# A change to a kernel

A Trainium2 kernel in raw Bass. Each change is traced through the code before it is run; then its result is given, and at the end why.

## The inputs

From the reference program:

~~~python
D_MODEL = 1024
BATCH = 1
SEQ = 1024
DEPTH = 2
HEAD_DIM = 64
N_MIXERS = 4
HEADS_PER_MIXER = D_MODEL // (N_MIXERS * HEAD_DIM)
GROUP_WIDTH = HEADS_PER_MIXER * HEAD_DIM
MIX_WIDTH = N_MIXERS * GROUP_WIDTH
BLOCK = 128
NORM_EPS = 1e-6
MLA_Q_RANK = 192
MLA_KV_RANK = 128
MLA_NOPE = 32
MLA_ROPE = 32
MLA_V = HEAD_DIM
ROPE_BASE = 10000.0
DILATED_PAIRS = ((128, 1), (512, 4), (2048, 16))
DIL_ALIGN = BLOCK * 16
SWA_WINDOW = 128
SWA_KV_HEADS = 2
SWA_GROUP = HEADS_PER_MIXER // SWA_KV_HEADS
N_GROUPS = 4
EXPERTS_PER_GROUP = 8
N_EXPERTS = N_GROUPS * EXPERTS_PER_GROUP
TOP_K = 2
D_EXPERT = 256
EXPERT_BLOCK = 128
IN_SPLITS = (MLA_Q_RANK, MLA_KV_RANK, MLA_ROPE, 3 * GROUP_WIDTH, 3 * GROUP_WIDTH, HEADS_PER_MIXER, GROUP_WIDTH, 2 * SWA_KV_HEADS * HEAD_DIM)
IN_WIDTH = sum(IN_SPLITS)
kernel_name = 'hybrid_headgroup_mla_dilated_fox_swa_hmoe'
_drawn_inputs = setup_inputs
def setup_inputs(seed: int = 0) -> dict:
    key = jax.random.key(seed)
    ks = jax.random.split(key, 20)
    def nrm(k, shape, scale):
        return jax.random.normal(k, shape, jnp.float32) * scale
    def gain(k, shape):
        return 1.0 + 0.02 * jax.random.normal(k, shape, jnp.float32)
    H = HEADS_PER_MIXER
    return {
        'x': nrm(ks[0], (BATCH, SEQ, D_MODEL), 1.0),
        'norm1_g': gain(ks[1], (DEPTH, D_MODEL)),
        'w_in': nrm(ks[2], (DEPTH, D_MODEL, IN_WIDTH), D_MODEL ** -0.5),
        'mla_gcq': gain(ks[3], (DEPTH, MLA_Q_RANK)),
        'mla_gckv': gain(ks[4], (DEPTH, MLA_KV_RANK)),
        'mla_wuq': nrm(ks[5], (DEPTH, MLA_Q_RANK, H * (MLA_NOPE + MLA_ROPE)), MLA_Q_RANK ** -0.5),
        'mla_wukv': nrm(ks[6], (DEPTH, MLA_KV_RANK, H * (MLA_NOPE + MLA_V)), MLA_KV_RANK ** -0.5),
        'qk_gq': gain(ks[7], (DEPTH, N_MIXERS, HEAD_DIM)),
        'qk_gk': gain(ks[8], (DEPTH, N_MIXERS, HEAD_DIM)),
        'fox_bf': 2.0 + 0.5 * jax.random.normal(ks[9], (DEPTH, H), jnp.float32),
        'sink': nrm(ks[10], (DEPTH, H), 0.5),
        'w_o': nrm(ks[11], (DEPTH, MIX_WIDTH, D_MODEL), 0.5 * MIX_WIDTH ** -0.5),
        'norm2_g': gain(ks[12], (DEPTH, D_MODEL)),
        'w_rg': nrm(ks[13], (DEPTH, D_MODEL, N_GROUPS), D_MODEL ** -0.5),
        'b_rg': nrm(ks[14], (DEPTH, N_GROUPS), 0.01),
        'w_re': nrm(ks[15], (DEPTH, D_MODEL, N_EXPERTS), D_MODEL ** -0.5),
        'b_re': nrm(ks[16], (DEPTH, N_EXPERTS), 0.01),
        'w1': nrm(ks[17], (DEPTH, N_EXPERTS, D_MODEL, D_EXPERT), D_MODEL ** -0.5),
        'w3': nrm(ks[18], (DEPTH, N_EXPERTS, D_MODEL, D_EXPERT), D_MODEL ** -0.5),
        'w2': nrm(ks[19], (DEPTH, N_EXPERTS, D_EXPERT, D_MODEL), D_EXPERT ** -0.5),
    }
def setup_inputs(seed=0):
    import zlib
    import numpy as np
    out = dict(_drawn_inputs(seed))
    spreads = {}
    factors = {'norm1_g': 2.763,
     'mla_gcq': 6.918,
     'mla_gckv': 5.742,
     'qk_gq': 3.596,
     'qk_gk': 4.575,
     'sink': 8.0}
    for name, (base, spread) in spreads.items():
        noise = np.random.default_rng([zlib.crc32(name.encode()), seed]).standard_normal(out[name].shape)
        drawn = base * np.exp(spread * noise) if base else spread * noise
        out[name] = jnp.asarray(drawn.astype(out[name].dtype))
    for name, factor in factors.items():
        out[name] = (out[name] * factor).astype(out[name].dtype)
    return out
~~~

## The kernel

This version passes the check below. Parts that the changes do not touch are left out, as marked.

~~~python
import itertools
from contextlib import ExitStack
import concourse.bass as bass
from concourse import mybir
ALU = mybir.AluOpType
ACT = mybir.ActivationFunctionType
AX = mybir.AxisListType
F32 = mybir.dt.float32
I32 = mybir.dt.int32
U32 = mybir.dt.uint32
P = 128
EPS = 1e-6
NEG = -1e30
HD = 64
HEADS = 4
MIXERS = 4
# ... lines 17 to 25 left out
        self.sem, self.per_pass = sem, per_pass
    def at(self, done, k):
        return done * self.per_pass + k
def trunk(nc, ins, consts, scratch, out):
    x_in = ins["x"]
    _, SEQ, D = x_in.shape
    L = ins["w_o"].shape[0]
    NT = SEQ // P
    KT = D // P
# ... lines 35 to 47 left out
    with ctx:
# ... lines 49 to 58 left out
        ident, ones, upto, before = (fixed[:, n * P:(n + 1) * P] for n in range(4))
        iota = fixed[:, 4 * P:5 * P]
        after = itertools.accumulate((5 * P, NT * NROPE, 1, 2 * NT, 1, 1))
# ... lines 62 to 88 left out
        s.NT = NT
# ... lines 90 to 133 left out
        s.before = before
# ... lines 135 to 168 left out
        attend_sems = attend_signals(s)
# ... lines 170 to 176 left out
        s.attend_sems = attend_sems
# ... lines 178 to 180 left out
        for layer in range(L):
            with nc.Block() as block:
                project(nc, s, project_sems, layer, block)
                attend(nc, s, attend_sems, layer, block)
# ... lines 185 to 193 left out
def keep_busy(pe, s, bank, count, cols=512):
# ... lines 195 to 206 left out
def load_w_in(sp, s, g, layer, chunks=range(len(CHUNKS))):
# ... lines 208 to 213 left out
    NT = s.NT
# ... lines 215 to 255 left out
def load_y(sp, s, g, t):
# ... lines 257 to 259 left out
    for a, b, place in ((0, 768, outer), (768, 1024, inner)):
        sp.dma_start(place, rows[:, :, a:b]).then_inc(g.x[t % 2].sem, 16)
def project(nc, s, g, layer, block):
    P_, NT, KT = P, s.NT, s.KT
    D = s.D
    x_t = [s.r_tile[:, j * 1024:(j + 1) * 1024] for j in range(2)]
# ... lines 266 to 284 left out
    def blockfn(block):
        @block.sync
        def _(sp):
            def load_turned(t):
                sp.dma_start(uT_flat[t % 2], ins["x_turned"][t]).then_inc(g.ux[t % 2].sem, 16)
            if layer == 0:
# ... lines 291 to 293 left out
                sp.dma_start(x_t[1], s.x_f[P:2 * P]).then_inc(g.x[1].sem, 16)
# ... lines 295 to 300 left out
            for t in range(NT):
                j = t % 2
                if layer > 0:
                    sp.wait_ge(g.xa.sem, g.xa.at(layer - 1, 4 * (t + 1)))
                    sp.dma_start(s.out_f[t * P:(t + 1) * P], x_t[j]).then_inc(g.xs[j].sem, 16)
                if t + 2 < NT and layer == 0:
                    sp.wait_ge(g.x_sq.sem, g.x_sq.at(0, t + 1))
                    sp.dma_start(x_t[j], s.x_f[(t + 2) * P:(t + 3) * P]).then_inc(g.x[j].sem, 16)
                    sp.wait_ge(g.mm.sem, g.mm.at(0, 6 * (t + 1)))
                    load_turned(t + 2)
                elif t + 2 < NT:
# ... lines 312 to 316 left out
                    sp.dma_start(x_t[j], s.h_dram[(t + 2) * P:(t + 3) * P]).then_inc(g.x[j].sem, 16)
# ... lines 318 to 378 left out
        def _(act):
# ... lines 380 to 391 left out
            def tile(i, j, last):
                t = 2 * i + j
                def evac(c):
# ... lines 395 to 406 left out
                    if c == 4:
                        nc.scalar.activation(s.fg[:, t, :], bk[b][:, 384:388], ACT.Copy,
                                             scale=s.rx[:, j, 2:3]).then_inc(g.mo.sem, 1)
                    nc.scalar.activation(dst, bk[b][:, 0:(384 if c == 4 else CHUNKS[c])], ACT.Copy,
                                         scale=s.rx[:, j, 2:3]).then_inc(g.mo.sem, 1)
# ... lines 412 to 433 left out
                for n in range(3):
                    q = 64 if n == 1 else P
                    nc.scalar.activation(latT[j][0:q, n, :], bk[5][0:q, n * P:(n + 1) * P], ACT.Copy,
                                         scale=s.gain_lat[0:q, n:n + 1]).then_inc(g.lo.sem, 1)
# ... lines 438 to 451 left out
        def _(dve):
            dve.wait_ge(g.small.sem, g.small.at(layer, 16))
            nc.vector.memset(s.junk[:, 2:3], 0.0).then_inc(g.ao.sem, 1)
            def add_rows(i, j):
                t = 2 * i + j
                dve.wait_ge(g.x[j].sem, x_loads(s, layer, i))
                for n, (a, b, place) in enumerate(y_places(s, t)):
                    if n >= 2:
                        dve.wait_ge(g.xa.sem, g.xa.at(layer - 1, 4 * t + n - 1))
                    nc.vector.tensor_tensor(x_t[j][:, a:b], x_t[j][:, a:b], place, ALU.add).then_inc(g.xa.sem, 1)
# ... lines 462 to 545 left out
        def _(pool):
# ... lines 547 to 552 left out
            def scale(t, m):
                n = 8 if m < 3 else 6
                heads = pm[m][:, t, 0:HD * n].rearrange("p (h c) -> p h c", c=HD)
                nc.gpsimd.tensor_tensor(heads, heads, bcast(s.rs[:, t, 8 * m:8 * m + n].unsqueeze(2), [P, n, HD]),
                                        ALU.mult).then_inc(g.sc.sem, 1)
            def rotate(t):
# ... lines 559 to 563 left out
                x1, x2 = hv[:, :, 32:48], hv[:, :, 48:64]
# ... lines 565 to 571 left out
                nc.gpsimd.tensor_tensor(x2, rot[:, 2], rot[:, 3], ALU.add).then_inc(g.rope.sem, 1)
# ... lines 573 to 595 left out
PAIRS = MIXERS * HEADS // 2
MIXER_OF = (1, 0, 2, 3)
# ... lines 598 to 607 left out
        self.bank, self.at = bank, at
# ... lines 609 to 614 left out
        self.items, at = [], 0
# ... lines 616 to 620 left out
        self.both = any(x.nk > 512 for x in self.items)
        self.slot = i % 3
        self.groups = [(g, min(4, at - g)) for g in range(0, at, 4)]
def plan_steps(nt):
    steps = []
# ... lines 626 to 633 left out
def plan_ring(steps):
# ... lines 635 to 642 left out
    ring.append(("norm", (PAIRS - 1, 1), "a"))
# ... lines 644 to 653 left out
def heads_at(st):
    if st.pair + 1 == PAIRS:
# ... lines 656 to 659 left out
def attend_signals(s):
    sig = s.counted
    NT = s.NT
    steps = plan_steps(NT)
    ring = plan_ring(steps)
    n = len(steps)
# ... lines 666 to 669 left out
    g.lw = sig("earlier_keys_biased", sum(it.qb > 0 for st in steps if st.m == 2 for it in st.items))
# ... lines 671 to 673 left out
    g.wo = sig("w_o_loaded", 16)
    g.lg = sig("logits_done", n)
    g.mx = sig("logits_biased", sum(len(st.items) for st in steps))
    g.nf = sig("sink_floors", sum(len(st.items) for st in steps if st.window) // 2)
    g.ex = sig("weights_ready", sum(len(st.items) for st in steps))
# ... lines 679 to 684 left out
    g.rd = sig("denominators_inverted", 2 * PAIRS)
    g.dw = sig("denominators_stored", 16 * 2 * PAIRS)
    g.dr = [sig(f"denominators_spread{j}", 32 * PAIRS) for j in range(2)]
    g.cw = sig("gate_sums_stored", 16)
    g.cu = [sig(f"gate_sums_spread{h}", 16) for h in range(HEADS)]
    g.on = sig("heads_out", 2 * PAIRS)
    g.nm = sig("heads_normalised", 2 * PAIRS)
    return g
def attend(nc, s, g, layer, block):
    NT, SEQ = s.NT, s.SEQ
# ... lines 695 to 697 left out
    steps = plan_steps(NT)
    ring = plan_ring(steps)
    ring_at = {(kind, key): n for n, (kind, key, _) in enumerate(ring)}
# ... lines 701 to 706 left out
    def spread_to(n):
        if n >= 2 * PAIRS - 4:
# ... lines 709 to 730 left out
    def last_of(pair):
        return sum(st.pair <= pair for st in steps)
    def items_to(i):
        return sum(len(st.items) for st in steps[:i + 1])
    def step_of(pair, qb):
        return next(st for st in steps if st.pair == pair and qb in st.qbs)
# ... lines 737 to 740 left out
        sem = g.ra if who == "a" else g.rv
# ... lines 742 to 744 left out
    def groups_done(i, who):
        n = ring_at["w", (i, len(steps[i].groups) - 1)]
        return emptied(n, who)
    def spread_denominators(sp, pair, half):
# ... lines 749 to 753 left out
        if n >= 2:
            sp.wait_ge(g.nm.sem, g.nm.at(layer, n - 1))
# ... lines 756 to 758 left out
    def normalise(pool, pair, half):
# ... lines 760 to 763 left out
        nc.gpsimd.tensor_tensor(mine, mine, spread_to(n).rearrange("p (t n) -> p t n", n=P),
                                ALU.mult).then_inc(g.nm.sem, 1)
    s.spread_denominators, s.normalise = spread_denominators, normalise
    @block.sync
    def _(sp):
# ... lines 769 to 776 left out
        for st in steps:
# ... lines 778 to 783 left out
            if st.k == 0 and st.pair == 4:
                sp.wait_ge(g.pv.sem, g.pv.at(layer, last_of(3)))
                sp.dma_start(s.w_o, s.ins["w_o"][layer].rearrange("(k p) n -> p k n", p=P)).then_inc(g.wo.sem, 16)
# ... lines 787 to 798 left out
    def _(pe):
# ... lines 800 to 839 left out
        def logits(st):
# ... lines 841 to 847 left out
            for n, qb in enumerate(st.qbs):
# ... lines 849 to 867 left out
        def values(st):
# ... lines 869 to 873 left out
            for n, qb in enumerate(st.qbs):
# ... lines 875 to 890 left out
        for i in range(AHEAD):
            logits(steps[i])
        for st in steps:
            if st.i + AHEAD < len(steps):
                logits(steps[st.i + AHEAD])
            for n in range(len(st.groups)):
                transpose_weights(st, n)
            if st.i > 0:
                values(steps[st.i - 1])
# ... lines 900 to 907 left out
        values(steps[-1])
        turn_denominators(PAIRS - 1, 1)
    @block.gpsimd
    def _(pool):
# ... lines 912 to 918 left out
        for st in steps:
            for pair, half in norm_at(st):
                if 2 * pair + half < 2 * PAIRS - 2:
# ... lines 922 to 927 left out
    def _(act):
        act.wait_ge(gp.gq.sem, gp.gq.at(layer, 1))
        for q in (1, 3):
            a, half = q // 2, q % 2
            act.wait_ge(g.tp.sem, g.tp.at(layer, q + 1))
            nc.scalar.activation((qT, kT)[a][0][:, 512 * half:512 * half + 512], ring_bank("qk", (0, q)), ACT.Copy,
                                 scale=s.gain_qk[:, MIXERS * a + MIXER_OF[0]:MIXERS * a + MIXER_OF[0] + 1]).then_inc(
                                     g.ra.sem, 1)
        def forget_gates():
# ... lines 937 to 939 left out
            nc.scalar.activation(s.fox[:, 1], s.fox[:, 1], ACT.Exp, scale=-1.0).then_inc(g.fxa.sem, 1)
            act.wait_ge(g.fxa.sem, g.fxa.at(layer, 2))
            nc.scalar.activation(s.fox[:, 2], s.fox[:, 1], ACT.Ln, bias=s.ones[:, 0:1]).then_inc(g.fxa.sem, 1)
        def exponentials(st):
            x = st.pair % 2
            for n, it in enumerate(st.items):
# ... lines 946 to 951 left out
                nc.scalar.activation(p, p, ACT.Exp, bias=top, scale=-1.0,
# ... lines 953 to 985 left out
        for i in range(AHEAD):
            exponentials(steps[i])
        for st in steps:
            for n in range(0, len(st.groups), 2):
                weights_out(st, n)
                if n == 0 and st.i + AHEAD < len(steps):
                    exponentials(steps[st.i + AHEAD])
# ... lines 993 to 999 left out
        heads_done(PAIRS - 1, 1)
    @block.vector
    def _(dve):
# ... lines 1003 to 1009 left out
        def forget_and_max(st):
            x = st.pair % 2
            lower = [it for it in st.items if it.qb > 0]
            for it in lower:
                at, nk = 512 * it.bank, it.nk - P
                nc.vector.tensor_tensor_reduce(
                    out=weights[st.slot][:, it.at * P:it.at * P + nk],
                    in0=s.bank_pairs[it.j][:, at:at + nk], in1=cum_keys[x][it.j][:, 0:nk], scale=1.0, scalar=3e38,
                    op0=ALU.add, op1=ALU.min, accum_out=floor[:, x, it.j, it.qb:it.qb + 1]).then_inc(g.lw.sem, 1)
            if lower:
                done = sum(it.qb > 0 for sp_ in steps[:st.i + 1] if sp_.m == 2 for it in sp_.items)
                dve.wait_ge(g.lw.sem, g.lw.at(layer, done))
            for it in st.items:
                at, nk = 512 * it.bank, it.nk - P
                nc.vector.tensor_tensor_reduce(
                    out=weights[st.slot][:, it.at * P + nk:it.at * P + nk + P],
                    in0=s.bank_pairs[it.j][:, at + nk:at + nk + P], in1=cum_diag[x][it.j][:, nk:nk + P], scale=1.0,
                    scalar=floor[:, x, it.j, it.qb:it.qb + 1] if it.qb > 0 else 3e38,
                    op0=ALU.add, op1=ALU.min, accum_out=negmax[:, x, it.j, it.qb:it.qb + 1]).then_inc(g.mx.sem, 1)
        def bias_and_max(st):
# ... lines 1030 to 1039 left out
            if st.i >= 3:
                last = ring_at["w", (st.i - 3, len(steps[st.i - 3].groups) - 1)]
# ... lines 1042 to 1045 left out
            for n, it in enumerate(st.items):
                at = 512 * it.bank
                nc.vector.tensor_tensor_reduce(
                    out=weights[st.slot][:, it.at * P:(it.at + it.nb) * P],
                    in0=s.bank_pairs[it.j][:, at:at + it.nk], in1=tab(st, it), scale=1.0, scalar=3e38,
# ... lines 1051 to 1101 left out
        for i in range(AHEAD):
            bias_and_max(steps[i])
        for st in steps:
# ... lines 1105 to 1107 left out
            if st.i + AHEAD < len(steps):
                bias_and_max(steps[st.i + AHEAD])
# ... lines 1110 to 1117 left out
        invert(PAIRS - 1, 1)
# ... lines 1119 to 1130 left out
SETS = 7
# ... lines 1132 to 1136 left out
def plan_units(experts_n):
# ... lines 1138 to 1154 left out
    left_by = {r: max(n for n, u in enumerate(units) if r in u.ranks) for r in needed}
    place = {r: (c, 0) for c, r in enumerate(needed[:SETS])}
    first_loads, todo = [(c, r) for c, r in enumerate(needed[:SETS])], needed[SETS:]
    for n, u in enumerate(units):
        u.sets, u.loads = [place[r] for r in u.ranks], []
        for r in u.ranks:
            if left_by[r] == n and todo:
                c, use = place[r]
                place[todo[0]] = (c, use + 1)
# ... lines 1164 to 1167 left out
def route_signals(s):
    sig = s.counted
    NT, E = s.NT, s.E
# ... lines 1171 to 1174 left out
    g.wo = sig("output_projected", NT - 2 * SQUARES)
    g.tc = sig("weights_combined", 4)
    g.sc = sig("rows_combined", 4 * SQUARES)
    g.pp = sig("pair_products", 7 * SQUARES)
    g.fc = sig("first_products_copied", SQUARES)
    g.su = sig("pair_sums", SUMS * SQUARES)
# ... lines 1181 to 1191 left out
    g.pl = sig("place_steps", PLACE_STEPS * NT)
    g.tb = sig("slots_summed", NT)
    g.gd = sig("gate_differences", 2 * NT)
    g.ge = sig("gate_exps", 2 * NT)
# ... lines 1196 to 1240 left out
def weight_sets(s, last_layer):
    n13, n2 = s.KT * 2 * s.F, s.F // P * s.D
    n = n13 + n2
    at = s.KT * s.coff[-1] + s.KT * CHUNKS[-1] - 2 * n
# ... lines 1245 to 1248 left out
    tiles = whole(s.r_tile[:, s.NT * s.D - n:s.NT * s.D])
# ... lines 1250 to 1252 left out
    return [middle, low, split, after_w_o, beside, *((top, tiles) if last_layer else (tiles, top))]
def tiles_at_sets(s, last_layer):
    return range(s.NT if last_layer else s.F // P)
CHOICE_STEPS, PLACE_STEPS, GATE_STEPS, RANK_STEPS = 14, 6, 6, 8
SQUARES, SUMS = 3, 9
def route_experts(nc, s, g, layer):
    NT, KT, D, R, NG, E, F = s.NT, s.KT, s.D, s.R, s.NG, s.E, s.F
# ... lines 1260 to 1266 left out
    x_t = pair_of(8192, D)
    hT = [a.rearrange("p (k n) -> p k n", k=KT) for a in pair_of(10240, D)]
    squares = w[:, 21248:21248 + D]
    at = [12288]
# ... lines 1271 to 1279 left out
    both, upto_now = [take(E) for _ in range(2)], [take(E) for _ in range(2)]
# ... lines 1281 to 1298 left out
    h_t = [s.r_tile[:, t * D:(t + 1) * D] for t in range(NT)]
    mix = [a.rearrange("p (k n) -> p k n", k=KT) for a in h_t]
    half, wide = KT // 2, D // 2
    b11, b12, b21, b22 = (s.w_o[:, half * a:half * (a + 1), wide * b:wide * (b + 1)] for a in range(2) for b in range(2))
    at_top = s.KT * s.coff[-1] + s.KT * CHUNKS[-1] - 3 * half * wide
    combined = [s.r_win[:, at_top + half * wide * n:at_top + half * wide * (n + 1)] for n in range(3)]
    combined.append(s.extra[:, 0:half * wide])
    t1, t2, t3, n4 = (a.rearrange("p (k n) -> p k n", k=half) for a in combined)
# ... lines 1307 to 1313 stand in the diff
    xg = pair_of(8192, D)
    xT = hT
    sil, hid = pair_of(21248, F), pair_of(21248 + 2 * F, F)
# ... lines 1317 to 1329 left out
    def load_x(eng, t):
        src = s.x_f if layer == 0 else s.out_f
        if layer > 0:
            xs = s.project_sems.xs[t % 2]
            eng.wait_ge(xs.sem, xs.at(layer - 1, 16 * (t // 2 + 1)))
        eng.dma_start(x_t[t % 2], rows(src, t)).then_inc(g.x[t % 2].sem, 16)
    with nc.Block() as block:
        @block.sync
        def _(sp):
            load_x(sp, 0)
            load_x(sp, 1)
# ... lines 1341 to 1344 left out
            s.spread_denominators(sp, PAIRS - 1, 1)
            if layer == 0:
                sp.reg_mov(s.reloads, 0)
            with passes(sp):
# ... lines 1349 to 1351 left out
                def load_w13(c, e):
                    for n, name in enumerate(("w1", "w3")):
# ... lines 1354 to 1358 left out
                for c, e in first_loads[:AT_ONCE]:
                    if c == AFTER_W_O:
                        sp.wait_ge(g.h.sem, g.h.at(layer, NT))
                    if c == SPLIT:
                        sp.wait_ge(g.pp.sem, g.pp.at(layer, 7 * SQUARES))
# ... lines 1364 to 1369 left out
                for n, (c, e) in enumerate(ranked):
# ... lines 1371 to 1377 left out
                for n in range(U):
# ... lines 1379 to 1388 left out
                    if n == U - 2:
                        sp.wait_ge(g.ym.sem, g.ym.at(done, n))
                        for t in tiles_at_sets(s, last_layer):
                            sp.dma_start(h_t[t], rows(s.h_dram, t)).then_inc(g.hb.sem, 16)
# ... lines 1393 to 1402 left out
            if last_layer:
# ... lines 1404 to 1406 left out
                for t in range(NT):
                    sp.wait_ge(g.ad.sem, 2 * (t + 1))
                    sp.dma_start(rows(s.out_f, t), h_t[t]).then_inc(g.st.sem, 16)
                sp.wait_ge(g.st.sem, 16 * NT)
        @block.gpsimd
        def _(pool):
            def combine(p, first, last):
# ... lines 1414 to 1416 left out
                for n in range(first, last):
                    to, a, b, op, read_by = sums[n]
                    if p > 0:
# ... lines 1420 to 1426 stand in the diff
            combine(0, 0, 1)
            s.normalise(pool, PAIRS - 1, 0)
            combine(0, 1, 4)
            s.normalise(pool, PAIRS - 1, 1)
            for p in range(1, SQUARES):
# ... lines 1432 to 1463 left out
                next_round(pool)
        @block.tensor
# ... lines 1466 to 1475 stand in the diff
                if part == 7:
                    mm.then_inc(g.wo.sem, 1)
            def pair_part(p, part):
                n, k0 = part // 2, 2 * (part % 2)
                a11, a12, a21, a22 = quarters(p)
                rows, weights, bank = ((a11, b11, 0), (a12, b21, 1), (s3, t3, 2), (s2, t2, 3), (a22, n4, 1), (s1, t1, 2),
# ... lines 1482 to 1493 stand in the diff
                    if n in combined_rows:
                        pe.wait_ge(g.sc.sem, g.sc.at(layer, 4 * p + combined_rows[n]))
                    if n in combined_weights:
                        pe.wait_ge(g.tc.sem, g.tc.at(layer, combined_weights[n]))
                rows = rows.rearrange("p (k n) -> p k n", k=half)
                for k in range(k0, k0 + 2):
                    mm = pe.matmul(bk[bank][:, :], rows[:, k, :], weights[:, k, :], start=(k == 0),
                                   stop=(k == half - 1))
                if k0 == 2:
                    mm.then_inc(g.pp.sem, 1)
            def transpose_h(t):
                pe.wait_ge(g.h.sem, g.h.at(layer, t + 1))
                if t > 0:
                    pe.wait_ge(g.xo.sem, g.xo.at(layer, 2 * t))
                    pe.wait_ge(g.lc.sem, g.lc.at(layer, t))
                xs = h_t[t].rearrange("p (q k) -> p k q", k=KT)
                for k in range(KT):
                    mm = pe.transpose(bk[4 + k // 4][:, (k % 4) * P:(k % 4 + 1) * P], xs[:, k, :], s.ident[:, :])
                mm.then_inc(g.hT.sem, 1)
            def router_logits(t):
                pe.wait_ge(g.xo.sem, g.xo.at(layer, 2 * t + 2))
                if t == 0:
                    pe.wait_ge(g.wr.sem, g.wr.at(layer, 32))
                for k in range(KT):
                    part = HD * (k % 2)
                    mm = pe.matmul(bk[5][part:part + R, 0:P], w_r[:, k, :], hT[t % 2][:, k, :], start=(k < 2),
                                   stop=(k >= KT - 2))
                mm.then_inc(g.lt.sem, 1)
            def turn_logits(t):
                pe.wait_ge(g.lc.sem, g.lc.at(layer, t + 1))
                pe.matmul(bk[6][:, 0:R], turned[t % 2][0:HD + R, :], both_parts[0:HD + R, :], start=True,
                          stop=True).then_inc(g.lm.sem, 1)
            def count_pairs(t):
                j = t % 2
                pe.wait_ge(g.ch.sem, g.ch.at(layer, CHOICE_STEPS * (t + 1) - 1))
                if t > 0:
                    pe.wait_ge(g.pl.sem, g.pl.at(layer, PLACE_STEPS * t))
                pe.matmul(bk[6][:, 64:64 + E], s.before[:, :], both[j], start=True, stop=False)
                pe.matmul(bk[6][:, 64:64 + E], s.ones[:, :], upto_now[1 - j], start=False, stop=True).then_inc(
                    g.ps.sem, 1)
            def sum_slots(t):
                j, last = t % 2, t == NT - 1
                pe.wait_ge(g.pl.sem, g.pl.at(layer, PLACE_STEPS * (t + 1)))
                if not last:
                    pe.wait_ge(g.gv.sem, g.gv.at(layer, GATE_STEPS * (t + 1)))
                for k in range(2):
                    mm = pe.matmul(bk[7][:, 0:P], code[j][:, k, :], place1[j][:, k, :],
                                   start=False, stop=(last and k == 1))
                mm.then_inc(g.tb.sem, 1)
# ... lines 1543 to 1565 left out
                rank_slots(bk[6], 0, slice(2 * E, P), 0)
                return rank_slots(bk[6], 1, slice(2 * E, P), 1)
            pe.matmul(bk[7][:, 0:P], s.ident[:, :], bcast(s.junk[:, 0:1], [P, P]), start=True, stop=False)
# ... lines 1569 to 1619 stand in the diff
            project_part(t + 1, 6)
            sum_slots(t - 1)
            project_part(t + 1, 7)
            count_pairs(t)
# ... lines 1624 to 1626 left out
            router_logits(t + 1)
            turn_logits(t + 1)
            sum_slots(t)
            keep_busy(pe, s, bk[1], 2)
            count_pairs(t + 1)
# ... lines 1632 to 1638 left out
            sum_slots(NT - 1)
# ... lines 1640 to 1719 left out
        def _(act):
            if not last_layer:
                load_tables(act, s, s.project_sems, layer + 1)
# ... lines 1723 to 1731 stand in the diff
                nc.scalar.activation(s.rx[:, t % 2, 1:2], s.rx[:, t % 2, 0:1], ACT.Sqrt,
                                     bias=s.eps[:, 0:1]).then_inc(g.rt.sem, 1)
            def gate_exps(t):
                j = t % 2
                act.wait_ge(g.gd.sem, g.gd.at(layer, 2 * t + 2))
                nc.scalar.activation(eg[j], dg[j], ACT.Exp, accum_out=sums[j][:, 0:1]).then_inc(g.ge.sem, 1)
                nc.scalar.activation(sums[j][:, 1:2], sums[j][:, 3:4], ACT.Exp).then_inc(g.ge.sem, 1)
            def copy_turned(t):
                act.wait_ge(g.lt.sem, g.lt.at(layer, t + 1))
                if t >= 2:
                    act.wait_ge(g.lm.sem, g.lm.at(layer, t - 1))
                nc.scalar.activation(turned[t % 2][0:HD + R, :], bk[5][0:HD + R, 0:P], ACT.Copy).then_inc(g.lc.sem, 1)
            def copy_product(p):
                act.wait_ge(g.pp.sem, g.pp.at(layer, 7 * p + 1))
# ... lines 1746 to 1756 stand in the diff
                done = count(act)
                def first_half(n):
                    j, col = n % 2, units[n].col
# ... lines 1760 to 1762 left out
                    nc.scalar.activation(y_t[j][:, 0:512], bk[6][:, :], ACT.Copy,
                                         scale=slot_gates[:, col:col + 1]).then_inc(g.ya.sem, 1)
                act.wait_ge(g.sg.sem, g.sg.at(done, 1) + layer)
                for n in range(U):
                    j, col = n % 2, E + units[n].col
                    act.wait_ge(g.hm.sem, g.hm.at(done, n + 1))
                    nc.scalar.activation(sil[j], bk[2 + j][:, 0:F], ACT.Silu,
                                         scale=slot_gates[:, col:col + 1]).then_inc(g.sl.sem, 1)
# ... lines 1771 to 1776 left out
                next_round(act)
        @block.vector
        def _(dve):
# ... lines 1780 to 1792 stand in the diff
                    (x11, x11, u2, 1, 0), (h11, x11, bk[1], 2, 1), (x2, x2, twice(bk[2]), 3, 0),
                    (u2, u2, bk[3], 4, 0), (x12, x12, u2, 4, 4), (x2, x2, twice(u2), 4, 4),
# ... lines 1795 to 1803 stand in the diff
                    dve.wait_ge(g.sc.sem, g.sc.at(layer, 4 * p + 3))
                if earlier:
                    dve.wait_ge(g.su.sem, g.su.at(layer, SUMS * p + earlier))
                done = v.tensor_tensor(to, a, b, ALU.add)
                if n <= SUMS:
                    done.then_inc(g.su.sem, 1)
                else:
                    done.then_inc(g.h.sem, 2)
            def evac_hT(t):
                dve.wait_ge(g.hT.sem, g.hT.at(layer, t + 1))
                if t == 1:
                    normal = s.attend_sems.nm
                    dve.wait_ge(normal.sem, normal.at(layer, 2 * PAIRS))
                for half in range(2):
                    v.tensor_tensor(
# ... lines 1819 to 1824 stand in the diff
                j = t % 2
                n = [0]
                def step(ins):
                    n[0] += 1
                    ins.then_inc(g.ch.sem, 1)
                def link(ins):
                    step(ins)
                    dve.wait_ge(g.ch.sem, g.ch.at(layer, CHOICE_STEPS * t + n[0]))
                dve.wait_ge(g.r.sem, g.r.at(layer, t + 1))
                dve.wait_ge(g.lm.sem, g.lm.at(layer, t + 1))
                step(v.scalar_tensor_tensor(out=gl[:, t, 0:NG], in0=bk[6][:, 0:NG], scalar=rr[:, t, 0:1],
                                            in1=s.route_b[:, 0:NG], op0=ALU.mult, op1=ALU.add))
                link(v.scalar_tensor_tensor(out=lg[j], in0=bk[6][:, NG:R], scalar=rr[:, t, 0:1],
                                            in1=s.route_b[:, NG:R], op0=ALU.mult, op1=ALU.add))
                link(v.max(gm[:, t, :], gl[:, t, :]))
                link(v.max_index(gi[j], gm[:, t, :], gl[:, t, :]))
                link(v.tensor_copy(gif[j], gi[j][:, 0:1]))
                link(v.tensor_scalar(other[j], s.iota[:, 0:NG], gif[j], -1.0, ALU.is_equal, ALU.add))
                link(v.scalar_tensor_tensor(out=masked[j].rearrange("p (g e) -> p g e", g=NG),
                                            in0=bcast(other[j].unsqueeze(2), [P, NG, s.PER]), scalar=BIG,
                                            in1=lg[j].rearrange("p (g e) -> p g e", g=NG),
                                            op0=ALU.mult, op1=ALU.add))
                link(v.max(em[:, t, :], masked[j]))
                link(v.max_index(ei[j], em[:, t, :], masked[j]))
                link(v.tensor_copy(eif[:, t, :], ei[j][:, 0:2]))
                step(v.tensor_scalar(masks[j][:, 0, :], s.iota[:, 0:E], eif[:, t, 0:1], None, ALU.is_equal))
                link(v.tensor_scalar(masks[j][:, 1, :], s.iota[:, 0:E], eif[:, t, 1:2], None, ALU.is_equal))
                link(v.tensor_tensor(both[j], masks[j][:, 0, :], masks[j][:, 1, :], ALU.add))
                step(v.tensor_tensor(upto_now[j], upto_now[1 - j], both[j], ALU.add))
                assert n[0] == CHOICE_STEPS, n[0]
                step2 = v.tensor_tensor(dg[j], gl[:, t, 0:NG], bcast(gm[:, t, 0:1], [P, NG]), ALU.subtract)
                step2.then_inc(g.gd.sem, 1)
                v.tensor_tensor(sums[j][:, 3:4], em[:, t, 1:2], em[:, t, 0:1], ALU.subtract).then_inc(g.gd.sem, 1)
            def place(t):
                j = t % 2
                n = [0]
                def step(ins):
                    n[0] += 1
                    ins.then_inc(g.pl.sem, 1)
                def link(ins):
                    step(ins)
                    dve.wait_ge(g.pl.sem, g.pl.at(layer, PLACE_STEPS * t + n[0]))
                if t >= 2:
                    dve.wait_ge(g.tb.sem, g.tb.at(layer, t - 1))
                for k in range(2):
                    step(v.tensor_scalar(code[j][:, k, 0:E], masks[j][:, k, :], s.targets[:, 2 * t + k:2 * t + k + 1],
                                         None, ALU.mult))
                if t == NT - 1:
                    v.memset(code[j][:, :, 2 * E:P], 0.0)
                dve.wait_ge(g.ps.sem, g.ps.at(layer, t + 1))
                link(v.tensor_tensor(prod[j], masks[j], bcast(bk[6][:, 64:64 + E].unsqueeze(1), [P, 2, E]), ALU.mult))
                link(v.tensor_reduce(rel[:, t, :], prod[j], AX.X, ALU.add))
                step(v.tensor_scalar(place1[j][:, 0, :], s.iota, rel[:, t, 0:1], None, ALU.is_equal))
                step(v.tensor_scalar(place1[j][:, 1, :], s.iota, rel[:, t, 1:2], None, ALU.is_equal))
                assert n[0] == PLACE_STEPS, n[0]
            def weigh(t):
                j = t % 2
                n = [0]
                def step(ins):
                    n[0] += 1
                    ins.then_inc(g.gv.sem, 1)
                def link(ins):
                    step(ins)
                    dve.wait_ge(g.gv.sem, g.gv.at(layer, GATE_STEPS * t + n[0]))
                dve.wait_ge(g.ge.sem, g.ge.at(layer, 2 * t + 2))
                link(v.scalar_tensor_tensor(out=sums[j][:, 2:3], in0=sums[j][:, 1:2], scalar=1.0,
                                            in1=sums[j][:, 0:1], op0=ALU.add, op1=ALU.mult))
                link(v.reciprocal(gates[:, t, 0:1], sums[j][:, 2:3]))
                link(v.tensor_tensor(gates[:, t, 1:2], gates[:, t, 0:1], sums[j][:, 1:2], ALU.mult))
                for k in range(2):
                    step(v.tensor_scalar(code[j][:, k, 2 * E:3 * E], masks[j][:, k, :], gates[:, t, k:k + 1], None,
                                         ALU.mult))
                step(v.tensor_scalar(code[j][:, :, 3 * E:4 * E], masks[j], rr[:, t, 0:1], None, ALU.mult))
                assert n[0] == GATE_STEPS, n[0]
# ... lines 1899 to 1945 left out
            dve.wait_ge(s.attend_sems.wo.sem, s.attend_sems.wo.at(layer, 16))
            for n, (to, a, b) in enumerate(((t1, b12, b11), (t3, b22, b12), (t2, b22, t1), (n4, b21, t2))):
# ... lines 1948 to 1990 stand in the diff
            dve.wait_ge(g.tb.sem, g.tb.at(layer, NT))
            v.tensor_copy(slots_t[:, :], bk[7][:, 0:P]).then_inc(g.t0.sem, 1)
            dve.wait_ge(g.p0.sem, g.p0.at(layer, 1))
# ... lines 1994 to 2005 left out
            weigh(NT - 1)
# ... lines 2007 to 2013 left out
            with passes(dve):
# ... lines 2015 to 2042 left out
                def next_codes(part):
                    n = 2 * NT
                    def wide(a, cols):
# ... lines 2046 to 2049 left out
                    if part == 0:
                        v.tensor_tensor(here, along(E), wide(flat[1], E), ALU.is_equal).then_inc(g.nv.sem, 1)
                        v.memset(next_code[:, :, E:2 * E], 0.0).then_inc(g.nv.sem, 1)
                        v.tensor_tensor(next_place, along(P), wide(flat[0], P), ALU.is_equal).then_inc(g.nv.sem, 1)
                    else:
                        dve.wait_ge(g.nv.sem, g.nv.at(done, 3))
                        for c in (2, 3):
                            v.tensor_tensor(next_code[:, :, E * c:E * (c + 1)], here, wide(flat[c], E),
                                            ALU.mult).then_inc(g.nv.sem, 1)
                        dve.wait_ge(g.nv.sem, g.nv.at(done, 5))
                        v.tensor_tensor(here, here, wide(s.targets, E), ALU.mult).then_inc(g.nv.sem, 1)
# ... lines 2061 to 2085 left out
            if last_layer:
                for t in range(NT):
                    dve.wait_ge(g.yg[t].sem, 32)
                    for k in range(2):
                        v.tensor_tensor(h_t[t], h_t[t], yg[t][k], ALU.add).then_inc(g.ad.sem, 1)
# ... lines 2091 to 2107 left out
    mult = sum(((dist >= 0) & (dist <= w) & (dist % dl == 0)).astype(np.float64)
               for w, dl in ((128, 1), (512, 4), (2048, 16)))
# ... lines 2110 to 2149 left out
def kernel(**inputs):
# ... lines 2151 to 2164 left out
    scratch = {
        "h": nc.dram_tensor("residual", (seq, d), F32, kind="Internal").ap(),
        "den": nc.dram_tensor("denominators", (depth, 2 * PAIRS, 2, seq // P // 2, P), F32, kind="Internal").ap(),
# ... lines 2168 to 2173 left out
~~~

## The check

Each version is built for the chip and then run in the instruction-level simulator with its race detector on. The run must end, and the outputs must be finite and agree with the reference within bounds. A version can fail by a data race, a semaphore race, a deadlock, NaN or inf, wrong values, a read of memory that it has not written, or a refusal by the build. The simulator fills memory that was never written with NaN and refuses most reads of bytes that still belong to an earlier tile. The race detector takes semaphore waits and drains, with what follows from them, as order. Queue order serves between TensorE's matmuls and transposes, except in the row-tile case below; on another engine it does not order a compute instruction's write after an earlier compute instruction's read, whatever the distance. It also counts as data races, when nothing orders them, two engines on one PSUM bank and 32-partition quadrant, reads included; two matmuls from different row tiles of one tiling mode into one bank and quadrant; and two Pool instructions in which different Q7 cores both read or both write the same 16 partitions, the cores being counted from each operand's start partition. A wait on an engine's compute instruction covers its earlier compute instructions. Most reads of SBUF or PSUM bytes last written under another tensor's name are refused, padding included.

## Change 1, to the kernel above

~~~diff
--- before.py
+++ after.py
@@ -1307,7 +1307,7 @@
     s1, s2, s3, s4 = (s.extra[:, half * (wide + P * n):half * (wide + P * (n + 1))] for n in range(4))
     u2 = s.r_win[:, 0:wide]
     def quarters(p):
-        return [h_t[2 * p + a][:, wide * b:wide * (b + 1)] for a in range(2) for b in range(2)]
+        return [h_t[2 * p + 1 + a][:, wide * b:wide * (b + 1)] for a in range(2) for b in range(2)]
     w13 = [a.rearrange("p (c k n) -> p c k n", c=2, k=KT) for a, _ in weight_sets(s, last_layer)]
     w2 = [a.rearrange("p (k n) -> p k n", k=F // P) for _, a in weight_sets(s, last_layer)]
     y_t = pair_of(6144, D)
@@ -1420,7 +1420,7 @@
                         pool.wait_ge(g.pp.sem, g.pp.at(layer, 7 * (p - 1) + read_by))
                     if n > 0:
                         pool.wait_ge(s.attend_sems.nm.sem, s.attend_sems.nm.at(
-                            layer, 2 * PAIRS - 1 + 2 * p // (NT // 2)))
+                            layer, 2 * PAIRS - 1 + (2 * p + 2) // (NT // 2)))
                     if n > 1:
                         pool.wait_ge(g.sc.sem, g.sc.at(layer, 4 * p + n))
                     nc.gpsimd.tensor_tensor(to, a, b, op).then_inc(g.sc.sem, 1)
@@ -1466,10 +1466,13 @@
         def _(pe):
             def project_part(t, part):
                 c, k0 = part // 4, 2 * (part % 4)
-                if t == 2 * SQUARES and part == 0:
+                if t == 0 and part == 3:
+                    normal = s.attend_sems.nm
+                    pe.wait_ge(normal.sem, normal.at(layer, 2 * PAIRS - 1))
+                if t > 0 and part == 0:
                     pe.wait_ge(g.su.sem, g.su.at(layer, SUMS * SQUARES))
-                if t == 2 * SQUARES + 1 and part == 4:
-                    pe.wait_ge(g.h.sem, g.h.at(layer, t - 1))
+                if t > 0 and part == 4:
+                    pe.wait_ge(g.h.sem, g.h.at(layer, t))
                 for k in range(k0, k0 + 2):
                     mm = pe.matmul(bk[2 * (t % 2) + c][:, :], mix[t][:, k, :], s.w_o[:, k, 512 * c:512 * c + 512],
                                    start=(k == 0), stop=(k == KT - 1))
@@ -1482,12 +1485,12 @@
                                        (s4, b22, 3))[n]
                 if n == 1 and k0 == 2:
                     normal = s.attend_sems.nm
-                    pe.wait_ge(normal.sem, normal.at(layer, 2 * PAIRS - 1 + 2 * p // (NT // 2)))
+                    pe.wait_ge(normal.sem, normal.at(layer, 2 * PAIRS - 1 + (2 * p + 2) // (NT // 2)))
                 if k0 == 0:
                     read_by = (SUMS * (p - 1) + 4, SUMS * (p - 1) + 7, SUMS * p, 0, SUMS * p + 2, SUMS * p + 3,
                                SUMS * p + 4)[n]
-                    if n == 3 and p > 0:
-                        pe.wait_ge(g.h.sem, g.h.at(layer, 2 * p))
+                    if n == 3 and p > 0 or n == 0 and p == 0:
+                        pe.wait_ge(g.h.sem, g.h.at(layer, 2 * p + 1))
                     elif read_by > 0:
                         pe.wait_ge(g.su.sem, g.su.at(layer, read_by))
                     combined_rows, combined_weights = {2: 1, 3: 3, 5: 2, 6: 4}, {2: 2, 3: 3, 4: 4, 5: 1}
@@ -1569,51 +1572,40 @@
             pe.wait_ge(g.bp.sem, g.bp.at(layer, 1))
             s_wo = s.attend_sems.wo
             pe.wait_ge(s_wo.sem, s_wo.at(layer, 16))
-            for part in range(14):
-                pair_part(0, part)
-            for p in range(1, SQUARES):
+            for part in range(8):
+                project_part(0, part)
+            for p in range(SQUARES):
                 def more(*parts):
                     for part in parts:
                         pair_part(p, part)
-                for n, t in enumerate((2 * p - 2, 2 * p - 1)):
-                    at = 7 * n
-                    more(at)
+                tiles = (0,) if p == 0 else (2 * p - 1, 2 * p)
+                more(0, 1)
+                for n, t in enumerate(tiles):
+                    if n == 1:
+                        more(7)
                     transpose_h(t)
-                    more(at + 1, at + 2)
+                    more(*((2, 3) if n == 0 else (8, 9)))
                     router_logits(t)
-                    more(at + 3)
+                    more(4 + 6 * n)
                     turn_logits(t)
-                    more(at + 4)
+                    more(5 + 6 * n)
                     if t > 0:
                         sum_slots(t - 1)
-                    more(at + 5)
+                    more(6 + 6 * n)
                     count_pairs(t)
-                    more(at + 6)
+                more(*(range(7, 14) if p == 0 else (13,)))
             t = 2 * SQUARES
-            project_part(t, 0)
-            transpose_h(t - 2)
-            project_part(t, 1)
-            project_part(t, 2)
-            router_logits(t - 2)
-            project_part(t, 3)
-            turn_logits(t - 2)
-            project_part(t, 4)
-            sum_slots(t - 3)
-            project_part(t, 5)
-            count_pairs(t - 2)
+            project_part(t + 1, 0)
             transpose_h(t - 1)
-            project_part(t, 6)
-            project_part(t, 7)
+            project_part(t + 1, 1)
             router_logits(t - 1)
-            project_part(t + 1, 0)
+            project_part(t + 1, 2)
             turn_logits(t - 1)
-            project_part(t + 1, 1)
-            sum_slots(t - 2)
-            project_part(t + 1, 2)
-            count_pairs(t - 1)
             transpose_h(t)
             project_part(t + 1, 3)
+            sum_slots(t - 2)
             project_part(t + 1, 4)
+            count_pairs(t - 1)
             router_logits(t)
             project_part(t + 1, 5)
             turn_logits(t)
@@ -1723,9 +1715,9 @@
             def scale(t):
                 act.wait_ge(g.h.sem, g.h.at(layer, t + 1))
                 act.dma_start(rows(s.h_dram, t), h_t[t]).then_inc(g.hs.sem, 16)
-                if t < 2 * SQUARES and t % 2 == 0:
-                    load_x(act, t + 2)
-                    load_x(act, t + 3)
+                for n in ((2,) if t == 0 else (t + 2, t + 3) if t % 2 else ()):
+                    if n < NT:
+                        load_x(act, n)
                 nc.scalar.activation(squares, h_t[t], ACT.Square, scale=D ** -0.5,
                                      accum_out=s.rx[:, t % 2, 0:1]).then_inc(g.sq.sem, 1)
                 act.wait_ge(g.sq.sem, g.sq.at(layer, t + 1))
@@ -1746,11 +1738,21 @@
                 if p > 0:
                     act.wait_ge(g.su.sem, g.su.at(layer, SUMS * (p - 1) + 6))
                 nc.scalar.activation(u2, bk[0][:, :], ACT.Copy).then_inc(g.fc.sem, 1)
+            scale(0)
             copy_product(0)
-            for t in range(NT):
+            copy_turned(0)
+            gate_exps(0)
+            for p in range(1, SQUARES + 1):
+                scale(2 * p - 1)
+                if p < SQUARES:
+                    copy_product(p)
+                copy_turned(2 * p - 1)
+                scale(2 * p)
+                gate_exps(2 * p - 1)
+                copy_turned(2 * p)
+                gate_exps(2 * p)
+            for t in range(2 * SQUARES + 1, NT):
                 scale(t)
-                if t % 2 == 0 and 0 < t // 2 + 1 < SQUARES:
-                    copy_product(t // 2 + 1)
                 copy_turned(t)
                 gate_exps(t)
             with passes(act):
@@ -1780,13 +1782,13 @@
             v = nc.vector
             def h_tile(t):
                 j = t % 2
-                dve.wait_ge(g.wo.sem, g.wo.at(layer, t - 2 * SQUARES + 1))
+                dve.wait_ge(g.wo.sem, g.wo.at(layer, 1 if t == 0 else 2))
                 dve.wait_ge(g.x[j].sem, g.x[j].at(layer, 16 * (t // 2 + 1)))
                 v.tensor_tensor(h_t[t], pairs[j][:, :], x_t[j], ALU.add).then_inc(g.h.sem, 1)
             def pair_sum(p, n):
                 h11, h12, h21, h22 = quarters(p)
-                x11, x12, x21, x22 = (x_t[a][:, wide * b:wide * (b + 1)] for a in range(2) for b in range(2))
-                x2 = x_t[1].rearrange("p (c n) -> p c n", c=2)
+                x11, x12, x21, x22 = (x_t[1 - a][:, wide * b:wide * (b + 1)] for a in range(2) for b in range(2))
+                x2 = x_t[0].rearrange("p (c n) -> p c n", c=2)
                 def twice(a):
                     return bcast(a.unsqueeze(1), [P, 2, wide])
                 to, a, b, product, earlier = (
@@ -1795,9 +1797,10 @@
                     (h21, x21, bk[1], 5, 6), (h22, x22, bk[2], 6, 6), (x12, x12, bk[2], 6, 5),
                     (h12, x12, bk[3], 7, 9))[n - 1]
                 dve.wait_ge(g.pp.sem, g.pp.at(layer, 7 * p + product))
-                if n in (1, 3):
-                    j = n // 2
-                    dve.wait_ge(g.x[j].sem, g.x[j].at(layer, 16 * (p + 1)))
+                if n == 1:
+                    dve.wait_ge(g.x[1].sem, g.x[1].at(layer, 16 * (p + 1)))
+                if n == 3:
+                    dve.wait_ge(g.x[0].sem, g.x[0].at(layer, 16 * (p + 2)))
                 if n == 1:
                     dve.wait_ge(g.fc.sem, g.fc.at(layer, p + 1))
                 if n == 2:
@@ -1819,6 +1822,7 @@
                         hT[t % 2][:, 4 * half:4 * half + 4, :], bk[4 + half].rearrange("p (k n) -> p k n", k=4),
                         bcast(s.gain2[:, 4 * half:4 * half + 4].unsqueeze(2), [P, 4, P]),
                         ALU.mult).then_inc(g.xo.sem, 1)
+            def root_hT(t):
                 dve.wait_ge(g.rt.sem, g.rt.at(layer, t + 1))
                 v.reciprocal(rr[:, t, :], bcast(s.rx[:, t % 2, 1:2], [P, 2])).then_inc(g.r.sem, 1)
             def choose(t):
@@ -1948,43 +1952,45 @@
                 if n >= 2:
                     dve.wait_ge(g.tc.sem, g.tc.at(layer, 2 * n - 3))
                 v.tensor_tensor(to, a, b, ALU.subtract).then_inc(g.tc.sem, 1)
-            for n in range(1, SUMS + 2):
-                pair_sum(0, n)
-            for p in range(1, SQUARES):
-                t = 2 * p - 2
+            h_tile(0)
+            for p in range(SQUARES):
+                def add_products(*steps):
+                    for n in steps:
+                        pair_sum(p, n)
+                t = max(0, 2 * p - 1)
                 evac_hT(t)
-                pair_sum(p, 1)
+                root_hT(t)
+                add_products(1, 2)
                 choose(t)
-                pair_sum(p, 2)
-                pair_sum(p, 3)
+                add_products(3)
                 place(t)
                 weigh(t)
-                for n in (4, 5, 6):
-                    pair_sum(p, n)
-                evac_hT(t + 1)
-                pair_sum(p, 7)
-                choose(t + 1)
-                pair_sum(p, 8)
-                pair_sum(p, 9)
-                place(t + 1)
-                weigh(t + 1)
-                pair_sum(p, 10)
+                if p == 0:
+                    add_products(4, 5, 6, 7, 8, 9, 10)
+                else:
+                    add_products(4)
+                    evac_hT(t + 1)
+                    root_hT(t + 1)
+                    add_products(5, 6, 7)
+                    choose(t + 1)
+                    add_products(8, 9)
+                    place(t + 1)
+                    add_products(10)
+                    weigh(t + 1)
             t = 2 * SQUARES
-            evac_hT(t - 2)
-            choose(t - 2)
-            place(t - 2)
-            weigh(t - 2)
             evac_hT(t - 1)
-            h_tile(t)
+            root_hT(t - 1)
             choose(t - 1)
+            evac_hT(t)
             place(t - 1)
             weigh(t - 1)
-            evac_hT(t)
+            root_hT(t)
             choose(t)
             h_tile(t + 1)
             place(t)
             evac_hT(t + 1)
             weigh(t)
+            root_hT(t + 1)
             choose(t + 1)
             place(t + 1)
             rank_experts()
~~~

### Trace

1. The hunks, in order.
- `quarters(p)`: a pair becomes tiles 2p+1, 2p+2 of `h_t`.
- Pool `combine`: the `nm` wait uses (2p+2)//4.
- `project_part`: waits on `nm`, `su`, `h`; now serves t=0 and t=7; banks `bk[2*(t%2)+c]`.
- `pair_part`: `nm` index; `h` wait of 2p+1 for n=3, p>0 and for n=0, p=0.
- PE order: tile 0 projected first, routing of tiles 0, (1,2), (3,4) inside pairs, new tail.
- ACT `scale`: x loads re-indexed.
- ACT order: `copy_product`, `copy_turned`, `gate_exps` re-interleaved.
- `h_tile`: `wo` values 1, 2; `pair_sum`: x buffers swapped, `x` waits.
- `root_hT` split from `evac_hT`.
- DVE order rewritten.

2. Counts. NT=8, SQUARES=3, PAIRS=8. `wo` per pass is 2, raised by tile 0 and tile 7. `h` runs 1 (`h_tile(0)`), 3, 5, 7 (`pair_sum(p,10)` adds 2), 8 (`h_tile(7)`). `scale(t)` needs t+1: tile 1 gets 3, tile 6 gets 7. Consistent.

3. The `nm` waits. (2p+2)//4 gives 0, 1, 1, so 15, 16, 16. Pair 0 holds tiles 1, 2 (first half, 15). Pair 1 holds 3, 4, and tile 4 is in the second half (16). `project_part(0,3)` covers k=6,7 and waits 15; the old p=0 wait also came just before k=6,7 (n=1, k0=2 of a12). `normalise(PAIRS-1,0)` follows `combine(0,0,1)` on Pool, which has no `pp` wait for p=0. No cycle forms.

4. Loads of x. SP loads tiles 0, 1. `scale(0)` loads 2 into `x_t[0]` after h≥1, so `h_tile(0)` has read it. `scale(1)` loads 3, 4 after h≥2, met at 3 when pair 0 ends. `scale(3)` loads 5, 6 after 5. `scale(5)` loads 7 after h≥6, met at 7. `g.x[1]`: tile 2p+1 is load p+1, matching `16 * (p + 1)`. `g.x[0]`: tile 2p+2 is load p+2, matching `16 * (p + 2)`. `h_tile(7)` waits 64 on `x[1]`. Each load follows a consumer that waited for the previous one, so each count has one meaning.

5. Banks 0, 1 at the start. `project_part(0,·)` writes `bk[0]`, `bk[1]`; `h_tile(0)` reads after wo≥1. `pair_part(0,0)` rewrites `bk[0]` after `h.at(layer, 1)`, which also precedes the n=1 write to `bk[1]`. Closed.

6. Deadlock in p=0? PE: parts 0,1 (pp=1), T0, 2,3, R0 (xo≥2), 4, L0 (lc≥1), 5, 6, C0 (ch≥13), 7–13. ACT: S0, CP0 (pp≥1), CT0, GE0. DVE: H0, E0, root0, sum1 (fc), sum2 (pp≥2), choose0 (lm), sum3 (pp≥3, part 5), place0 (ps), weigh0, sums 4–10. Part 8 waits su≥2, part 10 su≥3, part 12 su≥4 (sum4 needs pp≥4, part 7). Every wait points backward.

7. Deadlock in p=1 (tiles 1, 2)? Part 0 waits su≥4 and part 2 waits su≥7, both from pair 0. Part 4 waits su≥9 and part 6 waits h≥3. `sum_slots(0)` needs place0 and weigh0. T2 needs xo≥4 and lc≥2. Part 8 waits su≥11, part 10 su≥12, and part 12 su≥13 (sum4, after part 7). R2 needs E2, which follows sum4 and weigh1; weigh1 needs GE1, after S2 (h≥3). Sum7 needs pp≥12 (part 9). Sum8 needs part 11, issued before `sum_slots(1)`. Sum10 needs part 13, after C2. It resolves, and p=2 repeats it shifted.

8. Tail. `project_part(7,0)` writes `bk[2]` after su≥27, which covers sums 8, 9. Part 4 writes `bk[3]` after h≥7, the sum10 read. T6 waits xo≥12, lc≥6. `count_pairs(5)` needs choose5 and place4. DVE E6 needs T6, issued before C5. H7 needs wo≥2 from part 7, which follows `sum_slots(5)`; place5 and weigh5 precede H7. No cycle.

9. Is `s.rx` overwritten early? Root6 now comes after weigh5. `scale(t+2)` rewrites `rx[:, t%2, 1:2]`, which root(t) reads. For t=0, S2 follows CT1, R1, E1, and E1 follows root0; the wait on E1's increment covers root0. For t=1, S3 waits h≥4, from sum10 of pair 1, after root1. For t=2, S4 follows CT3 and E3, after root2. For t=4, S6 follows CT5 and E5, after root4. For t=5, S7 waits h≥8 (H7), after root5. All ordered.

10. `squares` and the accumulator. Each Square is followed by `act.wait_ge(g.sq…)`, so the next rewrite is ordered. The Sqrt read of `rx[…,0:1]` by S(t) is covered by root(t)'s `rt` wait, then by the chains of step 9.

11. `dg`, `sums`, `eg` (double buffered). choose(t+2) rewrites `dg[j]` and `sums[j][:,3:4]`, read by GE(t). weigh(t) waits `ge` and precedes choose(t+2): weigh4 precedes choose6, weigh5 precedes choose7. GE(t+2) rewrites `sums[j][0:2]` after `gd` from choose(t+2), which follows weigh(t) and so covers it. `masks[j]` rewritten by choose(t+2) is ordered after weigh(t)'s last reads only through a DVE wait; the `link` waits inside choose cover earlier DVE work.

12. `u2`. CP(p) waits su≥9(p−1)+6, the last read. CP1 sits after S1, and sum1 waits `fc`. `bk[0]` rewrite by part 0 of p waits su≥9(p−1)+4, which follows sum1's `fc` wait.

13. Bank 5. R(t) writes `bk[5]` after xo≥2t+2, and CT(t) reads after `lt`. T(t+1) rewrites `bk[4]`, `bk[5]` after xo and lc. In the tail T6 follows L5, which waited lc≥6. Ordered.

14. Bank 6, the new PE order. Columns 0:R (logits) and 64:96 (counts) share `bk[6]`, and the Trainium skill page "PSUM — Partial Sum Buffer" states that two engines on one bank and quadrant collide even at disjoint columns. In the loop, L(t+1) follows T(t+1), which waits xo≥2t+2 only, and R(t+1), which waits E(t+1), after place(t) on DVE; covered. Tail: L5 follows R5 and E5, after place4. C5 waits ch≥83, after choose5's reads. DVE then runs E5, root5, choose5, E6, place5, with E6 now before place5. PE runs C5, R6 (xo≥14, E6), part 5, L6. Does anything make L6 wait for place5's read `bk[6][:, 64:64 + E]`? L6 waits lc≥7: CT6 follows S6 and GE5 (gd≥12, choose5), and `lt` from R6. `sum_slots(4)` waits pl≥30, place4 only. C5 waits pl≥30. `sum_slots(5)` (pl≥36) comes after L6. No wait reaches place5. The old order ran place(t−1) before `evac_hT(t)`, and that gave the order.

15. Tile 7 for comparison: `place(6)` precedes `evac_hT(7)`, so L7 is covered through R7.

16. Weighing. Counts, x loads, `rx` and the schedule close. `turn_logits(6)` writes `bk[6]` on TensorE while `place(5)` reads `bk[6]` on VectorE, all 128 partitions, with no wait between them in either direction: place5 waits only ps≥6, raised by C5 before L6. The detector should report a PSUM bank conflict in layer 0.

Verdict before the run: it fails with a data race (chance of passing: 6 in 100).

### Result

The version failed with a data race.

~~~text
PsumBankConflict: PSUM bank conflict (core 0): PE WRITE(banks3) and the earlier DVE READ(banks3) both use PSUM bank 6, partitions 0-31, and nothing orders them: the earlier instruction is DVE instruction #757 and engine PE is only synchronized with DVE instructions through #754.
Prior Instruction I-8281 : DVE TensorTensor wait:S[pairs_counted]>=6 out=[dt.float32@r_proj_set+13258:[[22528, 128], [1, 64]]] in=[dt.float32@r_proj_set+13002:[[22528, 128], [1, 64]], dt.float32@banks3_set+64:[[1024, 128], [0, 2], [1, 32]]] op=AluOpType.mult  update:S[place_steps]++1
Current Instruction I-5955 :  PE Matmult wait:S[turned_logits_copied]>=7 out=[dt.float32@banks3_set:[[1024, 128], [1, 36]]] in=[dt.float32@r_proj_set+14769:[[22528, 100], [1, 36]], dt.float32@r_proj_set+22272:[[22528, 100], [1, 128]]] start_tensor_calc=True stop_tensor_calc=True tile_size=(128, 128) tile_position=(0, 0)  update:S[router_logits_done]++1
~~~

## Trying a fix

Step 14 found this. DVE #757, waiting `pairs_counted` >= 6, is `place(5)`'s read of bank 6; the PE write, waiting `turned_logits_copied` >= 7, is `turn_logits(6)`, synchronised only through #754. `place(5)` must again precede `evac_hT(6)`, whose `xo` gates `router_logits(6)`; other tiles keep that order.

~~~diff
--- before.py
+++ after.py
@@ -1982,6 +1982,6 @@
             root_hT(t - 1)
             choose(t - 1)
+            place(t - 1)
             evac_hT(t)
-            place(t - 1)
             weigh(t - 1)
             root_hT(t)
~~~

`router_logits(6)` waits `xo` >= 14, now raised after `place(5)`, so `turn_logits(6)` behind it is ordered too. No cycle forms: `place(5)` needs `count_pairs(5)`, which TensorE issues before `router_logits(6)` and after `transpose_h(6)`, with no need of `evac_hT(6)`. No count changes. The remaining risk is a second fault after this point, such as a weight load over reordered buffers or something in layer 1; that seems less likely than a pass. Chance of passing: 84 in 100.

The patched version passed the check.

The run confirms the cure in the simulator, both layers included; the patched version was not run on a chip. It gives up the early `evac_hT(6)`, so `router_logits(6)` now also waits behind `place(5)`. The "must again precede" in the text before the patch is too strong: `sum_slots(5)`, which waits for `place_steps` 36, could be moved ahead of `turn_logits(6)` instead; no run tried that.

## Why change 1 failed

The Trainium skill, "PSUM — Partial Sum Buffer", states that two engines on one bank and quadrant collide even at disjoint columns, here 64 to 95 against 0 to 35. Before the change, `place(5)` stood ahead of `evac_hT(6)`, so the wait of `router_logits(6)` on `g.xo`, which `evac_hT(6)` raises, covered the read. On a chip the harm comes when the two overlap: the same page reports a collision error with status 1004 and mostly wrong data for the reader.

The trace in hindsight. Step 14 decided it, and what it found holds. Two steps say "only" too strongly, without effect on the verdict: in step 14 `transpose_h` also waits on `g.h` and `g.lc`, and in step 16 `place(5)` also waits on `g.tb` at 4, which `sum_slots(3)` raises well before `turn_logits(6)`.

Step 3 rested on left-out lines: the meaning of `nm` values 15 and 16 as tile halves was inferred, and the body of `normalise` is printed in part. Step 6 took the `sc` waits as met, though part of the Pool loop is left out. Step 9 listed t=0, 1, 2, 4, 5 and skipped t=3. The patched version moves only `place(t - 1)` ahead of `evac_hT(t)` in the tail, and its pass settles these doubts for the simulator; the trace named no second fault, and none showed.

To carry over. When a change reorders steps on one engine's queue, list the PSUM accesses, reads or writes, that another engine's accesses were ordered after only through a wait on a later instruction. Check per bank and quadrant, not per column, that each access still precedes the instruction waited on or that another wait covers it, including in the hand-written tail.
